# A change to a kernel

A Trainium2 kernel in raw Bass. Each change is traced through the code before it is run; then its result is given, and at the end why.

## The inputs

From the reference program:

~~~python
D_MODEL = 1024
BATCH = 1
SEQ = 1024
DEPTH = 2
N_META = 16
A_HEADS = 8
HEAD_DIM = 64
A_WIDTH = A_HEADS * HEAD_DIM
KV_RANK = 256
IDX_HEADS = 4
IDX_DIM = 64
TOPK_MAX = 256
Q_BLOCK = 128
ROPE_THETA = 500000.0
ROT_DIM = HEAD_DIM // 4
B_HEADS = 8
B_HEAD_DIM = 64
B_WIDTH = B_HEADS * B_HEAD_DIM
DECAY_LORA = 64
AAA_LORA = 64
MV_LORA = 32
GATE_LORA = 160
GN_EPS = 64e-5
FFN_HIDDEN = 4 * D_MODEL
NORM_EPS = 1e-6
A_COLS = A_WIDTH + KV_RANK + IDX_HEADS * IDX_DIM + IDX_DIM + IDX_HEADS
B_COLS = 3 * B_WIDTH + DECAY_LORA + AAA_LORA + GATE_LORA
IN_COLS = A_COLS + B_COLS
kernel_name = "hymba_dsa_rwkv7_hybrid_trunk"
~~~

The reference program's inputs, by name, type and shape:

~~~text
x: float32 [1, 1024, 1024]
meta_tokens: float32 [16, 1024]
norm_mix_pre: float32 [2, 1024]
norm_mix_post: float32 [2, 1024]
norm_ffn_pre: float32 [2, 1024]
norm_ffn_post: float32 [2, 1024]
w_in: float32 [2, 1024, 2916]
mu_shift: float32 [2, 1824]
kv_norm: float32 [2, 256]
w_uk: float32 [2, 256, 64]
w_uv: float32 [2, 256, 64]
idx_k_norm_g: float32 [2, 64]
idx_k_norm_b: float32 [2, 64]
time_w0: float32 [2, 512]
time_w2: float32 [2, 64, 512]
time_a0: float32 [2, 512]
time_a2: float32 [2, 64, 512]
time_g2: float32 [2, 160, 512]
time_k_k: float32 [2, 512]
time_k_a: float32 [2, 512]
time_r_k: float32 [2, 512]
ln_x_w: float32 [2, 512]
ln_x_b: float32 [2, 512]
w_in_vmix: float32 [1, 1024, 32]
mu_vmix: float32 [1, 32]
time_v0: float32 [1, 512]
time_v2: float32 [1, 32, 512]
w_o: float32 [2, 1024, 1024]
w_up: float32 [2, 1024, 4096]
w_down: float32 [2, 4096, 1024]
~~~

## The kernel

This version passes the check below. Parts that the changes do not touch are left out, as marked.

~~~python
from contextlib import ExitStack, contextmanager
import numpy as np
import concourse.bass as bass
from concourse import mybir
F32 = mybir.dt.float32
I32 = mybir.dt.int32
U8 = mybir.dt.uint8
ALU = mybir.AluOpType
ACT = mybir.ActivationFunctionType
P = 128
D = 1024
KT = D // P
SEQ, META = 1024, 16
T = SEQ + META
DEPTH = 2
SLICES, SW = 3, 348
W = SLICES * SW
CH = 64
NCH = -(-T // CH)
ZW = NCH * CH
HEAD = 64
TOPK = 256
KV = 256
FFN = 4 * D
MT_FFN = FFN // P
QB = 128
NQB = -(-T // QB)
FIRST_SEL = TOPK // QB
NSEL = NQB - FIRST_SEL
RING = 4
# ... lines 31 to 36 left out
NZ = 24
# ... lines 38 to 40 left out
UNITS = NZ + KT + MT_FFN + KT * (FFN // D)
# ... lines 42 to 54 left out
ACOL, NA_ = {}, 0
# ... lines 56 to 58 left out
ITEMS = ("u0", "u1", "center", "u2", "kivar", "rot_qi0", "u3", "rot_qi1", "rot_ki", "u4", "u5", "u6", "csq", "u7", "u8",
         "key", "val", "u9", "rot_q0", "rot_q1", "u10", "rot_q2", "rot_q3", "u11", "rot_key",
         *(f"u{n}" for n in range(12, NZ)))
TRI = {name: n % 2 for n, name in enumerate(ITEMS)}
TRI_USES = [sum(t == side for t in TRI.values()) for side in range(2)]
TRI_USE = {name: sum(TRI[m] == TRI[name] for m in ITEMS[:n]) for n, name in enumerate(ITEMS)}
VIRTUAL = [name for name in ITEMS if name[0] != "u"]
ARENA = KT * W + MT_FFN * W
U0, Z0 = 0, KT * W
SC0 = Z0 + NZ * ZW
# ... lines 69 to 75 stand in the diff
X_A0 = Z0 + Z_QI * ZW
X_KK0 = SC0
X_VF0 = X_S0 + 4 * ZW
X_ROWS0 = X_KK0 + 4 * ZW
X_HEADS0 = X_ROWS0 + W
HEADS = 8
HSUM, HSPREAD = 4 * HEADS, 4 * P
# ... lines 83 to 89 stand in the diff
PT0 = SM0 + 4 * W
PTW = 2 * (NQB - 1) * P
assert PT0 + 2 * PTW <= Z0 and NQB * P <= PTW
ATT0 = TAIL0 + 2 * P
QX0 = ATT0 + 4 * P
assert QX0 + P <= TAIL0 + 1048
def chunk_buffers():
# ... lines 97 to 102 left out
    at = {}
    for name, n in sizes.items():
        space = next(s for s in spaces if s[0] + n <= s[1])
        at[name] = space[0]
        space[0] += n
    return at
CB = chunk_buffers()
# ... lines 110 to 155 left out
class Tally:
    def __init__(self, eng, sems, **credit):
        self.eng, self.sems, self.n, self.i, self.per = eng, sems, dict(credit), None, {}
    def value(self, name, more=0):
        n = self.n[name] + more
        return self.i * self.per.get(name, 0) + n if self.i is not None and self.per.get(name, 0) else n
    def next(self, name, more=1):
        self.n[name] = self.n.get(name, 0) + more
        return self.value(name)
# ... lines 165 to 167 left out
    def loop(self, times, **per):
        start = dict(self.n)
        with self.eng.Fori(0, times) as i:
            self.i, self.per = i, per
            for name in per:
                self.n.setdefault(name, 0)
            yield i
            self.i, self.per = None, {}
        for name, n in self.n.items():
            was = start.get(name, 0)
            assert n - was == per.get(name, 0), (name, n - was, per.get(name, 0))
            self.n[name] = was + times * (n - was)
def trunk(nc, h_in, units, small, params, consts, rope, heads, out):
    with ExitStack() as ctx:
        def sb(name, cols, dt=F32):
            return ctx.enter_context(nc.sbuf_tensor(name, [P, cols], dt))
        arena = sb("arena", ARENA)
        ring = sb("ring", RING * D)
# ... lines 186 to 190 left out
        stat = little[:, 7 * NSEL + 4 * NQB:7 * NSEL + 4 * NQB + 20]
        omka = little[:, 7 * NSEL + 4 * NQB + 20:7 * NSEL + 4 * NQB + 24]
        ps = ctx.enter_context(nc.psum_tensor("ps", [P, 8, 512], F32))
        h_dram = nc.dram_tensor("h_scratch", (KT, P, W), F32, kind="Internal").ap()
        att_dram = nc.dram_tensor("att_scratch", (P, 4, W), F32, kind="Internal").ap()
        v_dram = nc.dram_tensor("vfirst_scratch", (4, P, T), F32, kind="Internal").ap()
        names = (
            "dve_done", "act_done",
            "consts_in", "small_in", "h_loaded", "h_stored", "v_stored", "v_in", "att_stored", "att_in",
# ... lines 200 to 206 stand in the diff
            "attn_in", "score_ready", "sm_ready", "prob_ready",
            "pt_ready", "pt_out", "pv_ready", "inv_ready", "att_out", "mask_ready", "mask_spread", "attn_done",
            "lora_in", "lora_ready", "lora_out", "kk_in", "kk_sq", "kk_sums", "kk_max", "kk_inv", "kk_ready", "kk_out", "heads_in",
# ... lines 210 to 212 left out
        S = {n: ctx.enter_context(nc.semaphore(n)) for n in names}
        landed = [ctx.enter_context(nc.semaphore(f"unit_landed{k}")) for k in range(RING)]
        h_landed = [ctx.enter_context(nc.semaphore(f"h_landed{k}")) for k in range(KT)]
        block = ctx.enter_context(nc.Block())
        def tile(base, k=0, n=W, stride=W):
            return arena[:, base + k * stride:base + k * stride + n]
        def four(base, n, stride=ZW):
# ... lines 220 to 228 left out
        def par(l, name, j=0, n=1):
            c = l * NP_ + PCOL[name] + j
            return prm[:, c:c + n]
        def ax(name, a=0, n=None):
            return aux[:, ACOL[name] + a:ACOL[name] + a + (n or AUX[name] - a)]
        def cb(name, n):
            at = CB[name]
            return arena[:, at:at + n] if at < ARENA else ax("cos", at - ARENA, n)
# ... lines 237 to 239 left out
            return ps[:, b, c0:c0 + 4 * n].rearrange("p (g n) -> p g n", g=4)
        def over4(ap):
            return ap.unsqueeze(1).broadcast_to([P, 4, ap.shape[1]])
        ident = const("ident")
        eps_norm, eps_gn = const("eps")[:, 0:1], const("eps")[:, 1:2]
        stage = arena[:, TAIL0:TAIL0 + W]
        rstd = arena[:, TAIL0:TAIL0 + W]
        junk = [arena[:, TAIL0 + 1048 + 264 * j:TAIL0 + 1048 + 264 * (j + 1)].bitcast(U8) for j in range(3)]
        omm = arena[:, TAIL0 + 1840:TAIL0 + 1840 + NZ]
# ... lines 249 to 261 stand in the diff
        pt = lambda u, r: arena[:, PT0 + (u % 2) * PTW + r * (NQB - 1) * P:PT0 + (u % 2) * PTW + PTW]\
            .rearrange("p (b q) -> p b q", q=P)
        rinv = z(Z_KI, 4 * P)
        att_t = arena[:, ATT0:ATT0 + 4 * P].rearrange("p (g q) -> p g q", g=4)
        flat = ps[:, :, :].rearrange("p b n -> p (b n)")
        relu = [arena[:, Z0 + Z_V * ZW + 512 * j:Z0 + Z_V * ZW + 512 * (j + 1)] for j in range(4)]
# ... lines 268 to 276 left out
        def rows(b):
            return min(QB, T - b * QB)
# ... lines 279 to 293 left out
        NLOG = len(logits)
# ... lines 295 to 297 left out
        packed = NQB - 1
        jobs = [(b, g) for b in range(packed) for g in range(4)] + [(packed, 0)]
        SCORES = 2 * (len(jobs) - 1) + 1
        members = lambda b: range(1 if b == packed else 2)
        ends = lambda u: 0 <= u < len(jobs) and (u + 1 == len(jobs) or jobs[u + 1][0] > jobs[u][0])
# ... lines 303 to 305 left out
        turn_at, spread_at, NTURN = {}, {}, 0
        for u in range(len(jobs) + 2):
# ... lines 308 to 310 left out
            if ends(u - 2):
                spread_at[jobs[u - 2][0]] = NTURN
                NTURN += 1
        turn_end = {u: turn_at[u] + len(members(b)) * len(turns(b)) for u, (b, g) in enumerate(jobs)}
        def score_col(u, r):
            if jobs[u][0] < 4:
                return 512 * (2 * (u % 2) + r)
            return 1024 * r
        def score_before(u):
# ... lines 320 to 332 stand in the diff
            def dma(o, i, name):
                nc.gpsimd.dma_start(o, i).then_inc(S[name], 16)
            dma(cst[:, :], consts, "consts_in")
            dma(prm[:, :], params, "consts_in")
# ... lines 337 to 347 stand in the diff
                    dst = z(ORDER[n])[:, 1:W]
                    pool.wait_ge(S["stage_in"], w.next("stage_in"))
                    nc.gpsimd.tensor_tensor(dst, dst, stage[:, 0:W - 1], ALU.add).then_inc(S["z_ready"], 1)
                    w.next("z_ready")
                def rope_on_pool(name, x, j):
                    tmp = rope_tmp[j % 2]
                    pool.wait_ge(S["turned"], w.next("turned"))
                    nc.gpsimd.tensor_tensor(tmp, tmp, ax("sin"), ALU.mult).then_inc(S["pool_done"], 1)
                    w.next("pool_done")
                    nc.gpsimd.tensor_tensor(x, x, ax("cos"), ALU.mult).then_inc(S["pool_done"], 1)
# ... lines 358 to 363 stand in the diff
                rope_on_pool("rot_q1", z(Z_Q + 1), 1)
                add_shifted(10)
                rope_on_pool("rot_q2", z(Z_Q + 2), 2)
# ... lines 367 to 369 left out
                for n in range(12, NZ):
                    add_shifted(n)
                pool.wait_ge(S["z_ready"], w.value("z_ready"))
# ... lines 373 to 375 left out
                for b in range(NQB):
# ... lines 377 to 383 left out
                    pool.wait_ge(S["att_out"], w.next("att_out"))
# ... lines 385 to 387 left out
                pool.wait_ge(S["att_stored"], w.next("att_stored", 16 * NQB))
# ... lines 389 to 392 left out
                dma(head_room, heads, "heads_in")
                dma(four(X_A0, T), att_dram[:, :, 0:T], "att_in")
                if l == 0:
                    pool.wait_ge(S["v_stored"], w.next("v_stored", 64))
                pool.wait_ge(S["mix_ready"], w.next("mix_ready", 5))
                for k in range(KT):
                    dma(h_at(k), h_dram[k] if l else h_in[k], "h_loaded")
# ... lines 400 to 409 stand in the diff
            pool.wait_ge(S["out_stored"], w.next("out_stored", 16 * KT))
        @block.tensor
        def _(pe):
            w = Tally(pe, S)
            mm = nc.tensor.matmul
            def project(count, rhs, first, group=1, ready=None):
                tiles_in = max(2, RING // group)
                visits = tiles_in * group // RING
                with w.loop(count // tiles_in, tile_out=tiles_in) as i:
                    for j in range(tiles_in):
                        pe.wait_ge(S["tile_out"], w.next("tile_out"))
                        b = SLICES * (j % 2)
                        for g in range(group):
                            u = j * group + g
                            pe.wait_ge(landed[u % RING], i * (16 * visits) + 16 * ((first + u) // RING + 1))
                            for k in range(KT):
                                if ready:
                                    pe.wait_ge(S[ready[0]], ready[1] + ready[2][k])
                                for s in range(SLICES):
                                    ins = mm(ps[:, b + s, 0:SW],
                                             ring[:, (u % RING) * D + k * P:(u % RING) * D + (k + 1) * P],
                                             rhs(g * KT + k)[:, slice_(s)],
                                             start=(g == 0 and k == 0), stop=(g == group - 1 and k == KT - 1))
                            ins.then_inc(S["unit_done"], 1)
# ... lines 434 to 445 left out
            def unit(l, n, extra=()):
                name, first = f"u{n}", l * UNITS + n
# ... lines 448 to 452 left out
                for k in range(KT):
# ... lines 454 to 458 left out
                    if k == KT - 1:
                        ins.then_inc(S["unit_done"], 1)
                    for j in extra[2 * k:2 * k + 2]:
                        logit(l, j)
            def logit(l, j):
                b, k0, kn, h = logits[j]
                r, n, at = HEAD * (h % 2), rows(b), l * NLOG + j
                if at >= 2:
                    pe.wait_ge(S["relu_ready"], at - 1)
                mm(ps[0:n, 6 + j % 2, 0:kn], z(Z_QI + h // 2)[r:r + HEAD, b * QB:b * QB + n],
                   z(Z_KI)[r:r + HEAD, k0:k0 + kn], start=True, stop=True).then_inc(S["logit_ready"], 1)
            def turn(l, name, lhs, src):
# ... lines 471 to 473 left out
                for s in range(SLICES):
                    ins = mm(ps[:, b + s, 0:SW], lhs, src[:, slice_(s)], start=True, stop=True)
# ... lines 476 to 481 stand in the diff
                kr = cb4("kr%d" % odd, P)
                kap, rt = kr[:, :, 0:CH], kr[:, :, CH:P]
# ... lines 484 to 487 left out
                def heads(out, lhs, rhs, start=True, stop=True):
# ... lines 489 to 551 left out
            for l in range(DEPTH):
                base = l * UNITS
# ... lines 554 to 621 left out
                for u in range(len(jobs) + 2):
                    if u < len(jobs):
                        b, g = jobs[u]
                        if score_before(u) > 0:
                            pe.wait_ge(S["sm_ready"], l * SCORES + score_before(u))
                        for k0 in range(0, SEL_W[b], 512):
                            kn = min(512, SEL_W[b] - k0)
                            for r in members(b):
                                c = score_col(u, r) + k0
                                if b == packed:
                                    ins = mm(flat[:, c:c + kn], qx, key[:, k0:k0 + kn], start=True, stop=True)
                                else:
                                    h = slice(HEAD * r, HEAD * (r + 1))
                                    ins = mm(flat[:, c:c + kn], z(Z_Q + g)[h, b * QB:(b + 1) * QB],
# ... lines 636 to 641 stand in the diff
                        for r in members(b):
                            pe.wait_ge(S["prob_ready"], w.next("prob_ready"))
                            for k0, kc in turns(b):
                                pe.wait_ge(S["pt_out"], l * NTURN + turned + 1)
                                for kb in range(k0, k0 + kc):
                                    kn = rows(kb)
# ... lines 648 to 652 left out
                    if ends(u - 2):
# ... lines 654 to 656 left out
                        pe.wait_ge(S["pt_out"], l * NTURN + turned + 1)
                        sums = stat[:, 8 * (b % 2):8 * (b % 2) + 8]
                        for g in range(1 if b == packed else 4):
                            for r in range(2):
                                col = 0 if b == packed else 2 * g + r
# ... lines 662 to 679 stand in the diff
                def lora(a, x):
                    nonlocal njob
                    pe.wait_ge(S["lora_out"], w.next("lora_out"))
                    b = SLICES * (njob % 2)
                    for s in range(SLICES):
                        ins = mm(ps[:, b + s, 0:SW], a, x[:, slice_(s)], start=True, stop=True)
# ... lines 686 to 689 left out
                pe.wait_ge(S["lora_out"], w.value("lora_out", 2))
# ... lines 691 to 708 left out
                used = 12 * l
# ... lines 710 to 735 left out
                for g in range(4):
                    if g == 0:
                        pe.wait_ge(S["post_used"], used + 7)
# ... lines 739 to 748 left out
                    pe.wait_ge(S["post_used"], used + 8 + g)
                    for s in range(SLICES):
                        ins = mm(ps[:, s, 0:SW], head_spread(g), head_rows[:, slice_(s)], start=True, stop=True)
                    ins.then_inc(S["spread_ready"], 1)
                pe.wait_ge(S["gate_out"], w.next("gate_out"))
                pe.wait_ge(S["post_used"], used + 12)
                pe.wait_ge(S["att_in"], 16 * (l + 1))
                project(KT, lambda k: tile(X_A0, k, W, ZW) if k < 4 else yv(k - 4), base + NZ,
# ... lines 757 to 765 stand in the diff
            w = Tally(act, S)
            go = nc.scalar.activation
            nc.scalar.sem_inc(S["tile_out"], 2)
            nc.scalar.sem_inc(S["pt_out"], 2)
            nc.scalar.sem_inc(S["lora_out"], 2)
            nc.scalar.sem_inc(S["y_out"], 1)
            for name, n in (("tile_out", 2), ("pt_out", 2), ("lora_out", 2)):
                w.skip(name, n)
            def root(n, b=0):
                act.wait_ge(S["sq_used"], w.value("sq_used", 2))
                go(thirds(rstd), banks(b), ACT.Sqrt, bias=eps_norm, scale=1.0 / n).then_inc(S["root_ready"], 1)
            def squares(count, src, sq, n, b=0, ready=False, landed=False):
                for k in range(count):
                    if landed:
                        act.wait_ge(h_landed[k], 16)
                    if ready:
                        act.wait_ge(S["h_ready"], w.next("h_ready"))
                    act.wait_ge(S["sq_used"], w.next("sq_used"))
                    go(sq[k % 2], src(k), ACT.Square).then_inc(S["sq_ready"], 1)
                root(n, b)
            def copies(count, dst, func=ACT.Copy, group=1):
                with w.loop(count // 2, unit_done=2 * group, tile_out=2) as i:
                    for j in range(2):
                        act.wait_ge(S["unit_done"], w.next("unit_done", group))
                        go(thirds(dst(i * 2 + j)), banks(SLICES * j), func).then_inc(S["tile_out"], 1)
# ... lines 791 to 801 stand in the diff
                    act.wait_ge(S["z_ready"], used)
                go(thirds(stage), banks(tri_bank(name)), ACT.Copy, scale=par(l, "mu", j)).then_inc(tri(name), 1)
                act.wait_ge(tri(name), tri_out(l, name))
                act.sem_inc(S["stage_in"], 1)
            def relus(l, js):
                for j in js:
                    b, k0, kn, h = logits[j]
                    at = l * NLOG + j
                    act.wait_ge(S["logit_ready"], at + 1)
                    if at >= 4:
                        act.wait_ge(S["relu_used"], at - 3)
                    go(relu[j % 4][0:rows(b), 0:kn], ps[0:rows(b), 6 + j % 2, 0:kn], ACT.Relu).then_inc(S["relu_ready"], 1)
            def turned_out(l, name, j):
# ... lines 815 to 817 left out
                go(thirds(rope_tmp[j % 2]), banks(tri_bank(name)), ACT.Copy).then_inc(tri(name), 1)
                act.wait_ge(tri(name), tri_out(l, name))
                act.sem_inc(S["turned"], 1)
# ... lines 821 to 845 left out
            for l in range(DEPTH):
# ... lines 847 to 881 left out
                act.wait_ge(S["virt_done"], virt_at(l, "val"))
                go(thirds(key), banks(tri_bank("key")), ACT.Copy).then_inc(tri("key"), 1)
                c = tri_bank("val")
                go(val[:, 0:8, :], ps[:, c, :].rearrange("p (b d) -> p b d", d=HEAD), ACT.Copy)
                go(val[0:rows(8), 8, :], ps[0:rows(8), c + 1, 0:HEAD], ACT.Copy).then_inc(tri("val"), 1)
# ... lines 887 to 896 left out
                act.wait_ge(S["c_ready"], l + 1)
                for n in range(12, NZ):
                    shifted(l, n)
# ... lines 900 to 913 stand in the diff
                            for k0, kc in turns(b):
                                act.wait_ge(S["pt_ready"], w.next("pt_ready"))
                                kn = rows(k0 + kc - 1)
                                go(pt(u - 1, r)[0:kn, k0:k0 + kc, :],
                                   ps[0:kn, 4 + turned % 2, 0:kc * P].rearrange("p (k q) -> p k q", q=P),
                                   ACT.Copy).then_inc(S["pt_out"], 1)
                                turned += 1
                    if ends(u - 2):
                        n = P if jobs[u - 2][0] == packed else 4 * P
                        act.wait_ge(S["pt_ready"], w.next("pt_ready"))
                        if jobs[u - 2][0]:
# ... lines 925 to 930 stand in the diff
                    go(yv(g), tile(X_KK0, g, W, ZW), ACT.Square).then_inc(S["kk_sq"], 1)
                act.wait_ge(S["attn_done"], w.next("attn_done"))
                go(z(Z_LORA)[0:64], z(Z_LORA)[0:64], ACT.Tanh).then_inc(S["act_done"], 1)
                act.wait_ge(S["act_done"], w.next("act_done"))
                go(z(Z_XG), z(Z_XG), ACT.Sigmoid).then_inc(S["act_done"], 1)
                act.wait_ge(S["act_done"], w.next("act_done"))
                go(z(Z_MISC)[0:32], z(Z_MISC)[0:32], ACT.Sigmoid).then_inc(S["act_done"], 1)
                act.wait_ge(S["act_done"], w.next("act_done"))
                act.sem_inc(S["lora_in"], 1)
                outs = [(dst, name, g) for dst, name in ((X_S0, "w0"), (X_A0, "a0"), (X_Y0, "v0"))[:3 if l else 2]
                        for g in range(4)]
                for j, (dst, name, g) in enumerate(outs):
                    if j == 4:
                        act.wait_ge(S["kk_max"], w.next("kk_max"))
                        go(head_rows, head_rows, ACT.Sqrt).then_inc(S["root_ready"], 1)
                    act.wait_ge(S["lora_ready"], w.next("lora_ready"))
                    go(thirds(tile(dst, g, W, ZW)), banks(SLICES * (j % 2)), ACT.Sigmoid,
                       bias=par(l, name, g), scale=1.0).then_inc(S["lora_out"], 1)
# ... lines 949 to 956 left out
                for g in range(4):
                    act.wait_ge(S["post_used"], 12 * l + g + 1)
                    go(tile(X_KK0, g, W, ZW), yv(g), ACT.Square).then_inc(S["gn_sq"], 1)
                act.wait_ge(S["var_ready"], w.next("var_ready"))
                go(thirds(head_rows), ps[0:HEADS, 0:SLICES, 0:SW], ACT.Sqrt, bias=eps_gn[0:HEADS], scale=1.0 / HEAD)\
                    .then_inc(S["root_ready"], 1)
                for g in range(4):
                    act.wait_ge(S["gate_ready"], w.next("gate_ready"))
                    go(thirds(tile(X_KK0, g, W, ZW)), banks(SLICES), ACT.Copy).then_inc(S["gate_out"], 1)
                copies(KT, lambda k: arena[:, bass.ds(k * W + MIX0, W)])
# ... lines 967 to 978 stand in the diff
        def _(dve):
            v = nc.vector
            for name, n in (("sq_used", 2), ("kk_out", 2), ("s_out", 2)):
                nc.vector.sem_inc(S[name], n)
            w = Tally(dve, S, tile_out=2, s_out=2, y_out=1, kk_out=2)
            def do(ins):
                ins.then_inc(S["dve_done"], 1)
                dve.wait_ge(S["dve_done"], w.next("dve_done"))
            def normed(l, gain):
                dve.wait_ge(S["root_ready"], w.next("root_ready"))
                do(v.reciprocal(rstd, rstd))
                for k in range(KT):
                    v.scalar_tensor_tensor(tile(U0, k), h_at(k), par(l, gain, k), rstd, ALU.mult, ALU.mult)\
                        .then_inc(S["u_ready"], 1)
                w.skip("u_ready", KT)
                dve.wait_ge(S["u_ready"], w.value("u_ready"))
            def sum_squares(src):
                for k in range(KT):
                    dve.wait_ge(S["tile_out"], w.next("tile_out"))
                    do(v.tensor_tensor(sq_one if k else sq_sum, src(k), src(k), ALU.mult))
                    if k:
                        do(v.tensor_tensor(sq_sum, sq_sum, sq_one, ALU.add))
                dve.sem_inc(S["sq_ready"], 1)
            def add_normed(l, src, gain, res):
                dve.wait_ge(S["root_ready"], w.next("root_ready"))
                do(v.reciprocal(rstd, rstd))
                scaled = []
                for k in range(KT + 1):
                    if k < KT:
                        v.scalar_tensor_tensor(src(k), src(k), par(l, gain, k), rstd, ALU.mult, ALU.mult)\
                            .then_inc(S["dve_done"], 1)
                        scaled.append(w.next("dve_done"))
                    if k == 0:
                        dve.wait_ge(S["h_loaded"], res_loaded)
                    else:
                        dve.wait_ge(S["dve_done"], scaled[k - 1])
                        v.tensor_tensor(h_at(k - 1), res(k - 1), src(k - 1), ALU.add).then_inc(S["h_ready"], 1)
                w.skip("h_ready", KT)
                dve.wait_ge(S["h_ready"], w.value("h_ready"))
            def rope(l, name, x, tmp):
                dve.wait_ge(S["virt_done"], virt_at(l, name))
                v.tensor_tensor(thirds(tmp), banks(tri_bank(name)), thirds(ax("sin")), ALU.mult).then_inc(tri(name), 1)
# ... lines 1021 to 1026 stand in the diff
                done = []
                for j, b in enumerate(blocks):
                    n, c = rows(b), slice(b - FIRST_SEL, b - FIRST_SEL + 1)
                    if j >= len(junk):
                        dve.wait_ge(S["dve_done"], done[j - len(junk)])
                    v.tensor_scalar(junk[j % 3][0:n, 0:SEL_W[b]], sc(b)[0:n], trial[0:n, c], None,
                                    ALU.is_ge, ALU.add, accum_out=count[0:n, c]).then_inc(S["dve_done"], 1)
                    done.append(w.next("dve_done"))
                dve.wait_ge(S["dve_done"], done[-1])
# ... lines 1036 to 1083 left out
            def dve_operands(w, i, odd):
                at = bass.ds(i * CH, CH)
# ... lines 1086 to 1147 left out
            for l in range(DEPTH):
# ... lines 1149 to 1205 left out
                for u in range(len(jobs) + 3):
                    if u < len(jobs):
# ... lines 1208 to 1212 left out
                        for r in members(b):
                            at = 16 + 2 * (u % 2) + r
# ... lines 1215 to 1219 left out
                        first, blocks, per_job = {0: (0, [2, 3], 1), 1: (0, [2, 3], 1), 2: (2, [4, 5], 2),
# ... lines 1221 to 1236 left out
                    if ends(u - 1):
                        b = jobs[u - 1][0]
                        sums = stat[:, 8 * (b % 2):8 * (b % 2) + (1 if b == packed else 8)]
# ... lines 1240 to 1257 left out
                        dve.sem_inc(S["att_out"], 1)
# ... lines 1259 to 1297 left out
                v.tensor_tensor(k4, k4, y4, ALU.mult).then_inc(S["dve_done"], 1)
# ... lines 1299 to 1330 left out
                for g in range(4):
# ... lines 1332 to 1334 left out
                    if g == 0:
                        dve.wait_ge(S["root_ready"], w.next("root_ready"))
# ... lines 1337 to 1339 left out
                dve.sem_inc(S["gn_inv"], 1)
# ... lines 1341 to 1343 left out
                dve.sem_inc(S["mix_ready"], 1)
                for g in range(4):
                    y = yv(g)
                    dve.wait_ge(S["spread_ready"], w.next("spread_ready"))
                    v.scalar_tensor_tensor(thirds(y), thirds(y), par(l, "lnw", g), banks(0), ALU.mult, ALU.mult)\
                        .then_inc(S["post_used"], 1)
                    dve.wait_ge(S["post_used"], w.next("post_used"))
                    do(v.scalar_tensor_tensor(y, y, par(l, "lnb", g), bonus(g), ALU.add, ALU.add))
                    dve.wait_ge(S["gate_out"], w.next("gate_out"))
                    v.tensor_tensor(y, y, gate(g), ALU.mult).then_inc(S["mix_ready"], 1)
# ... lines 1354 to 1366 stand in the diff
    import numpy as _np
    import concourse.bacc as _bacc
    from concourse import mybir as _mybir
# ... lines 1370 to 1372 left out
    h = _np.concatenate([f["meta_tokens"], f["x"][0], zeros(W - T, D)], axis=0).T.reshape(KT, P, W)
# ... lines 1374 to 1384 left out
    units = _np.concatenate([blocks(w) for l in range(DEPTH)
                             for w in (columns(l), f["w_o"][l], f["w_up"][l], f["w_down"][l])], axis=0)
    def small(l):
# ... lines 1388 to 1419 left out
~~~

## The check

Each version is built for the chip and then run in the instruction-level simulator with its race detector on. The run must end, and the outputs must be finite and agree with the reference within bounds. A version can fail by a data race, a semaphore race, a deadlock, NaN or inf, wrong values, a read of memory that it has not written, or a refusal by the build. The simulator fills memory that was never written with NaN and refuses most reads of bytes that still belong to an earlier tile.

## Change 1, to the kernel above

~~~diff
--- before.py
+++ after.py
@@ -69,7 +69,16 @@
 SEL_W = [min(P * (b + 1), T) for b in range(NQB)]
 SC_AT = [sum(SEL_W[FIRST_SEL:b]) for b in range(NQB)]
 TAIL0 = SC0 + sum(SEL_W[FIRST_SEL:])
-HID0 = KT * W
+SPLIT, HALF = W // 2, W // 4
+SQUARES = FFN // D
+PRODUCTS = 7
+PAIRS = 2 * SQUARES * KT // 2
+TU0 = KT * W
+HID0 = TU0 + 6 * W
+WS0 = HID0 + KT * W
+TH0 = WS0 + 4 * W
+OUT0 = TH0 + 6 * W
+assert OUT0 + KT * W <= ARENA and 8 * 4 * P <= 4 * W
 assert TAIL0 + 1840 + NZ <= ARENA
 X_S0 = U0
 X_Y0 = Z0 + Z_Q * ZW
@@ -83,7 +92,8 @@
 assert X_VF0 + 3 * T <= Z0 and X_HEADS0 + HSUM + HSPREAD <= ARENA
 MIX0 = Z0 + Z_R * ZW
 H0 = MIX0 + KT * W
-SQ0 = H0 + KT * W
+SQ0 = Z0
+assert WS0 + 4 * W <= H0
 KEY0 = Z0 + Z_C * ZW
 VAL0 = Z0 + (Z_C + 1) * ZW
 SM0 = U0
@@ -200,7 +210,8 @@
             "out_stored",
             "unit_done",
             "tile_out", "z_ready",
-            "sq_ready", "sq_used", "root_ready", "u_ready", "h_ready", "mix_ready", "hid_ready",
+            "sq_ready", "sq_used", "root_ready", "u_ready", "h_ready", "mix_ready",
+            "products", "acc_free", "first_out", "sums_ready", "weights_ready",
             "tri0", "tri1", "virt_done", "stage_in", "omm_ready", "ki_sq", "ki_root", "ki_normed", "csq_ready", "c_root",
             "c_ready", "turned", "roped", "pool_done", "var_ready", "wi_ready",
             "idx_in", "logit_ready", "relu_ready", "relu_used",
@@ -249,13 +260,30 @@
         mask01 = arena[:, TAIL0:TAIL0 + 2 * P]
         h_at = lambda k: tile(H0, k)
         mix_at = lambda k: tile(MIX0, k)
-        f_at = lambda k: tile(U0, k)
+        f_at = lambda k: tile(OUT0, k)
         sq_at = [tile(SQ0, j) for j in range(2)]
         zsq = [z(22), z(23)]
         ki_sq, ki_rstd, c_rstd = z(20), z(21), z(20)
         rope_tmp = [z(16), z(17)]
         sq_sum, sq_one = ax("cos", 0, W), ax("cos", W, W)
-        res_at = lambda k: tile(HID0, k)
+        res_at = lambda k: tile(U0, k)
+        acc_at = lambda n: ps[:, 2 * (n % 4):2 * (n % 4) + 2, 0:HALF]
+        first_of, u_sum = ax("w2a2", 0, SPLIT), ax("w2a2", SPLIT, SPLIT)
+        def side_of(base, k, side):
+            return arena[:, base + k * W + side * SPLIT:base + k * W + (side + 1) * SPLIT]
+        def parts(base, k0, k1, side):
+            return arena[:, base + k0 * W:base + k1 * W].rearrange("p (k n) -> p k n", n=W)[:, :, side * SPLIT:(side + 1) * SPLIT]
+        def t_at(base, i, k0, k1):
+            at = base + (0, 1, None, 2)[i - 1] * 4 * SPLIT
+            return arena[:, at + k0 * SPLIT:at + k1 * SPLIT].rearrange("p (k n) -> p k n", n=SPLIT)
+        def w_sum(p, i):
+            at = WS0 + (p % 2) * 4 * 4 * P + (i - 1) * 4 * P
+            return arena[:, at:at + 4 * P]
+        def pair_slots(q, j):
+            pos = NZ + KT + 2 * j + q * KT
+            return pos, pos % RING, pos % RING + 1
+        halves = lambda ap: ap.rearrange("p (s n) -> p s n", s=2)
+        sums_of = lambda l, q: 5 * ((SQUARES + 1) * l + q)
         key = tile(KEY0)
         val = arena[:, VAL0:VAL0 + NQB * HEAD].rearrange("p (b d) -> p b d", d=HEAD)
         sm = [[tile(SM0, 2 * j + r) for r in range(2)] for j in range(2)]
@@ -320,13 +348,22 @@
             return 2 * (u - 1) if jobs[u][0] < 4 else 2 * u
         @block.sync
         def _(sp):
-            for k in range(RING):
-                sp.dma_start(ring[:, k * D:(k + 1) * D], units[k]).then_inc(landed[k], 16)
-            with sp.Fori(1, DEPTH * UNITS // RING) as i:
-                for k in range(RING):
-                    sp.wait_ge(S["unit_done"], i * RING + (k + 1 - RING))
-                    sp.dma_start(ring[:, k * D:(k + 1) * D],
-                                 units[bass.ds(i * RING + k, 1)].rearrange("a p n -> (a p) n")).then_inc(landed[k], 16)
+            def source(at):
+                l, pos = divmod(at, UNITS)
+                if pos < NZ + KT:
+                    return at
+                q, i = divmod(pos - NZ - KT, 2 * KT)
+                first = l * UNITS + NZ + KT
+                return first + KT * q + i if i < KT else first + MT_FFN + SQUARES * (i - KT) + q
+            for at in range(DEPTH * UNITS):
+                k = at % RING
+                if at >= RING:
+                    l, pos = divmod(at - RING, UNITS)
+                    if pos < NZ + KT:
+                        sp.wait_ge(S["unit_done"], l * (NZ + KT) + pos + 1)
+                    else:
+                        sp.wait_ge(S["products"], PRODUCTS * (l * PAIRS + (pos - NZ - KT) // 2 + 1))
+                sp.dma_start(ring[:, k * D:(k + 1) * D], units[source(at)]).then_inc(landed[k], 16)
         @block.gpsimd
         def _(pool):
             w = Tally(pool, S)
@@ -337,11 +374,15 @@
             for k in range(KT):
                 nc.gpsimd.dma_start(h_at(k), h_in[k]).then_inc(h_landed[k], 16)
             for l in range(DEPTH):
-                dma(ax("w2a2", 0, NA_ - 2 * W), small[l], "small_in")
                 if l:
                     for k in range(KT):
                         pool.wait_ge(S["h_ready"], w.next("h_ready"))
+                        if k == 0:
+                            dma(ax("w2a2", 0, NA_ - 2 * W), small[l], "small_in")
                         dma(h_dram[k], h_at(k), "h_stored")
+                else:
+                    dma(ax("w2a2", 0, NA_ - 2 * W), small[l], "small_in")
+                if l:
                     pool.wait_ge(S["h_stored"], w.next("h_stored", 16 * KT))
                 dma(ax("cos", 0, 2 * W), rope, "small_in")
                 def add_shifted(n):
@@ -358,6 +399,20 @@
                     pool.wait_ge(S["pool_done"], w.next("pool_done"))
                     nc.gpsimd.tensor_tensor(x, x, tmp, ALU.add).then_inc(S["roped"], 1)
                     w.next("roped")
+                def weight_sums(l, q, j):
+                    p = l * PAIRS + q * KT // 2 + j
+                    pos, a, b = pair_slots(q, j)
+                    quarter = lambda k, right: ring[:, k * D + right * 4 * P:k * D + (right + 1) * 4 * P]
+                    for k in (a, b):
+                        pool.wait_ge(landed[k], 16 * ((l * UNITS + pos) // RING + 1))
+                    if p >= 2:
+                        pool.wait_ge(S["products"], PRODUCTS * (p - 1))
+                    for i, x, y, op in ((1, quarter(b, 0), quarter(b, 1), ALU.add),
+                                        (2, w_sum(p, 1), quarter(a, 0), ALU.subtract),
+                                        (3, quarter(a, 0), quarter(b, 0), ALU.subtract),
+                                        (4, quarter(a, 1), w_sum(p, 2), ALU.subtract)):
+                        nc.gpsimd.tensor_tensor(w_sum(p, i), x, y, op).then_inc(S["weights_ready"], 1)
+                        pool.wait_ge(S["weights_ready"], w.next("weights_ready"))
                 pool.wait_ge(S["small_in"], 32 * (l + 1))
                 add_shifted(3)
                 rope_on_pool("rot_q0", z(Z_Q), 0)
@@ -400,10 +455,14 @@
                 for k in range(KT):
                     pool.wait_ge(S["h_ready"], w.next("h_ready"))
                     dma(h_dram[k], h_at(k), "h_stored")
-                pool.wait_ge(S["h_stored"], w.next("h_stored", 16 * KT))
-                pool.wait_ge(S["unit_done"], (l + 1) * UNITS - (FFN // D - 1))
-                for k in range(KT):
-                    dma(res_at(k), h_dram[k], "h_loaded")
+                for q in range(2 * SQUARES):
+                    for j in range(KT // 2):
+                        weight_sums(l, q, j)
+                    if q == 2 * SQUARES - 2:
+                        pool.wait_ge(S["h_stored"], w.next("h_stored", 16 * KT))
+                        pool.wait_ge(S["products"], PRODUCTS * (l * PAIRS + (2 * SQUARES - 1) * KT // 2))
+                        for k in range(KT):
+                            dma(res_at(k), h_dram[k], "h_loaded")
             for k in range(KT):
                 pool.wait_ge(S["h_ready"], w.next("h_ready"))
                 dma(out[k], h_at(k), "out_stored")
@@ -476,6 +535,40 @@
                 ins.then_inc(S["virt_done"], 1)
             def out_of(l, name):
                 pe.wait_ge(tri(name), tri_out(l, name))
+            def seven(l, q, j):
+                p = l * PAIRS + q * KT // 2 + j
+                pos, a, b = pair_slots(q, j)
+                raw, t = (U0, TU0) if q % 2 == 0 else (HID0, TH0)
+                have = sums_of(l, 0 if q % 2 == 0 else 1 + q // 2)
+                quarter = lambda k, right: ring[:, k * D + right * 4 * P:k * D + (right + 1) * 4 * P]
+                upper, lower = (lambda k, side: side_of(raw, k, side)), (lambda k, side: side_of(raw, 4 + k, side))
+                t_ = lambda i: (lambda k: t_at(t, i, k, k + 1)[:, 0])
+                fresh = j == 0 and (q == 0 or q % 2 == 1)
+                def product(i, lhs, rhs, sums=0, weights=0, ready=None):
+                    n = PRODUCTS * p + i
+                    if n >= 4:
+                        pe.wait_ge(S["acc_free"], n - 3)
+                    if fresh and sums:
+                        pe.wait_ge(S["sums_ready"], have + sums)
+                    if weights:
+                        pe.wait_ge(S["weights_ready"], 4 * p + weights)
+                    for k in range(KT // 2):
+                        if ready:
+                            pe.wait_ge(S["u_ready"], ready + k)
+                        for s in range(2):
+                            ins = mm(acc_at(n)[:, s], lhs[:, k * P:(k + 1) * P], rhs(k)[:, s * HALF:(s + 1) * HALF],
+                                     start=(k == 0), stop=(k == KT // 2 - 1))
+                    ins.then_inc(S["products"], 1)
+                for k in (a, b):
+                    pe.wait_ge(landed[k], 16 * ((l * UNITS + pos) // RING + 1))
+                first = 2 * KT * l + KT + 1 if fresh and q == 0 else None
+                product(0, quarter(a, 0), lambda k: upper(k, 0), sums=1 if q else 0, ready=first)
+                product(1, quarter(a, 1), lambda k: lower(k, 0), sums=2, ready=first and first + 4)
+                product(2, w_sum(p, 2), t_(2), sums=3, weights=2)
+                product(3, w_sum(p, 3), lambda k: upper(k, 1), sums=4, weights=3)
+                product(4, w_sum(p, 1), t_(1), weights=1)
+                product(5, quarter(b, 1), t_(4), sums=5)
+                product(6, w_sum(p, 4), lambda k: lower(k, 1), weights=4)
             def pe_chunk(w, odd):
                 bh, kh, vh, m, mt, x, off, bm, akt, s_, u_, lb, lk = (
                     cb4(n) for n in ("bh", "kh", "vh", "m", "mt", "x", "off", "bm", "akt", "s", "u", "lb", "lk"))
@@ -636,6 +729,18 @@
                                              key[h, k0:k0 + kn], start=True, stop=True)
                                 if k0 + kn == SEL_W[b]:
                                     ins.then_inc(S["score_ready"], 1)
+                    if 2 <= u:
+                        b, g = jobs[u - 2]
+                        if g == 0 and b >= 2:
+                            pe.wait_ge(S["att_out"], l * NQB + b - 1)
+                        pe.wait_ge(S["pt_out"], 2 + l * NTURN + turn_end[u - 2])
+                        for kb in range(b + 1):
+                            kn = rows(kb)
+                            for r in range(2):
+                                ins = mm(ps[HEAD * r:HEAD * (r + 1), 6 + b % 2, g * P:(g + 1) * P], val[0:kn, kb, :],
+                                         pt(u, 0 if b == packed else r)[0:kn, kb, :], start=(kb == 0), stop=(kb == b))
+                        if ends(u - 2):
+                            ins.then_inc(S["pv_ready"], 1)
                     if 1 <= u <= len(jobs):
                         b, g = jobs[u - 1]
                         turned = turn_at[u - 1]
@@ -662,18 +767,6 @@
                                 ins = mm(ps[HEAD * r:HEAD * (r + 1), 4 + turned % 2, g * P:(g + 1) * P],
                                          sums[:, col:col + 1].broadcast_to([P, HEAD]), ident, start=True, stop=True)
                         ins.then_inc(S["pt_ready"], 1)
-                    if 2 <= u:
-                        b, g = jobs[u - 2]
-                        if g == 0 and b >= 2:
-                            pe.wait_ge(S["att_out"], l * NQB + b - 1)
-                        pe.wait_ge(S["pt_out"], 2 + l * NTURN + turn_end[u - 2])
-                        for kb in range(b + 1):
-                            kn = rows(kb)
-                            for r in range(2):
-                                ins = mm(ps[HEAD * r:HEAD * (r + 1), 6 + b % 2, g * P:(g + 1) * P], val[0:kn, kb, :],
-                                         pt(u, 0 if b == packed else r)[0:kn, kb, :], start=(kb == 0), stop=(kb == b))
-                        if ends(u - 2):
-                            ins.then_inc(S["pv_ready"], 1)
                 pe.wait_ge(S["pt_out"], 2 + (l + 1) * NTURN)
                 pe.wait_ge(S["lora_in"], w.next("lora_in"))
                 njob = 0
@@ -757,9 +850,9 @@
                         ready=("mix_ready", 5 * l, (1, 1, 1, 1, 2, 3, 4, 5)))
                 norm_sums(1, [sq_sum])
                 norm_sums(KT, sq_at)
-                project(MT_FFN, lambda k: tile(U0, k), base + NZ + KT, ready=("u_ready", 2 * KT * l + KT, range(1, KT + 1)))
-                pe.wait_ge(S["hid_ready"], w.next("hid_ready"))
-                project(KT, lambda k: tile(HID0, k), base + NZ + KT + MT_FFN, group=FFN // D)
+                for q in range(2 * SQUARES):
+                    for j in range(KT // 2):
+                        seven(l, q, j)
                 norm_sums(1, [sq_sum])
         @block.scalar
         def _(act):
@@ -791,11 +884,11 @@
                         w.skip("tile_out", 1)
             def plain(l, n):
                 name = f"u{n}"
-                act.wait_ge(S["unit_done"], l * UNITS + n + 1)
+                act.wait_ge(S["unit_done"], l * (NZ + KT) + n + 1)
                 go(thirds(z(ORDER[n])), banks(tri_bank(name)), ACT.Copy).then_inc(tri(name), 1)
             def shifted(l, n):
                 name, j = f"u{n}", ORDER[n]
-                act.wait_ge(S["unit_done"], l * UNITS + n + 1)
+                act.wait_ge(S["unit_done"], l * (NZ + KT) + n + 1)
                 go(thirds(z(j)), banks(tri_bank(name)), ACT.Copy, scale=omm[:, j:j + 1])
                 used = l * NSHIFT + shifted_before(n)
                 if used:
@@ -900,14 +993,6 @@
                 w.skip("unit_done", NZ)
                 turned = 0
                 for u in range(len(jobs) + 2):
-                    if u < len(jobs):
-                        b, g = jobs[u]
-                        for r in members(b):
-                            c = 8 * (b % 2) + 2 * g + r
-                            x, at = sm[u % 2][r][:, 0:SEL_W[b]], 16 + 2 * (u % 2) + r
-                            act.wait_ge(S["sm_ready"], w.next("sm_ready"))
-                            go(x, x, ACT.Exp, scale=-1.0, bias=stat[:, at:at + 1],
-                               accum_out=stat[:, c:c + 1]).then_inc(S["prob_ready"], 1)
                     if 1 <= u <= len(jobs):
                         b, g = jobs[u - 1]
                         for r in members(b):
@@ -925,6 +1010,14 @@
                             act.wait_ge(S["att_out"], l * NQB + jobs[u - 2][0])
                         go(rinv[:, 0:n], ps[:, 4 + turned % 2, 0:n], ACT.Copy).then_inc(S["pt_out"], 1)
                         turned += 1
+                    if u < len(jobs):
+                        b, g = jobs[u]
+                        for r in members(b):
+                            c = 8 * (b % 2) + 2 * g + r
+                            x, at = sm[u % 2][r][:, 0:SEL_W[b]], 16 + 2 * (u % 2) + r
+                            act.wait_ge(S["sm_ready"], w.next("sm_ready"))
+                            go(x, x, ACT.Exp, scale=-1.0, bias=stat[:, at:at + 1],
+                               accum_out=stat[:, c:c + 1]).then_inc(S["prob_ready"], 1)
                 w.skip("pt_out", turned)
                 for g in range(4):
                     act.wait_ge(S["kk_in"], w.next("kk_in"))
@@ -967,12 +1060,11 @@
                 w.skip("sq_used", 1)
                 root(D)
                 squares(KT, h_at, sq_at, D, ready=True)
-                early = MT_FFN // 2
-                assert HID0 + early * W <= H0
-                copies(early, lambda k: arena[:, bass.ds(k * W + HID0, W)], ACT.Relu)
-                act.wait_ge(S["h_stored"], w.next("h_stored", 16 * KT * (1 if l == 0 else 2)))
-                copies(MT_FFN - early, lambda k: arena[:, bass.ds(k * W + (HID0 + early * W), W)], ACT.Relu)
-                copies(KT, lambda k: arena[:, bass.ds(k * W + U0, W)], group=FFN // D)
+                for p in range(l * PAIRS, (l + 1) * PAIRS):
+                    act.wait_ge(S["products"], PRODUCTS * p + 1)
+                    if p:
+                        act.wait_ge(S["acc_free"], PRODUCTS * (p - 1) + 3)
+                    go(halves(first_of), acc_at(PRODUCTS * p), ACT.Copy).then_inc(S["first_out"], 1)
                 w.skip("sq_used", 1)
                 root(D)
         @block.vector
@@ -1021,6 +1113,70 @@
                 do(v.tensor_tensor(x, x, ax("cos"), ALU.mult))
                 dve.wait_ge(tri(name), tri_out(l, name))
                 do(v.tensor_tensor(x, x, tmp, ALU.add))
+            def operand_sums(raw, t, i, k0, k1, last=True):
+                b11, b12 = parts(raw, k0, k1, 0), parts(raw, k0, k1, 1)
+                b21, b22 = parts(raw, 4 + k0, 4 + k1, 0), parts(raw, 4 + k0, 4 + k1, 1)
+                if i == 1:
+                    ins = v.tensor_tensor(t_at(t, 1, k0, k1), b12, b11, ALU.subtract)
+                elif i == 2:
+                    ins = v.tensor_tensor(t_at(t, 2, k0, k1), b22, t_at(t, 1, k0, k1), ALU.subtract)
+                elif i == 3:
+                    ins = v.tensor_tensor(b12, b22, b12, ALU.subtract)
+                else:
+                    ins = v.tensor_tensor(t_at(t, 4, k0, k1), b21, t_at(t, 2, k0, k1), ALU.subtract)
+                do(ins)
+                if last:
+                    dve.sem_inc(S["sums_ready"], 1)
+            def quarters(l, q, j):
+                p = l * PAIRS + q * KT // 2 + j
+                base = HID0 if q % 2 == 0 else OUT0
+                c = [[halves(side_of(base, 2 * j + k, side)) for side in range(2)] for k in range(2)]
+                n = PRODUCTS * p
+                m1, m2, m6, m7, m5, m4, m3 = (acc_at(n + i) for i in range(PRODUCTS))
+                first, u = halves(first_of), halves(u_sum)
+                def add(o, x, y, used=0):
+                    do(v.tensor_tensor(o, x, y, ALU.add))
+                    if used:
+                        dve.sem_inc(S["acc_free"], used)
+                def rectified(x):
+                    do(v.scalar_tensor_tensor(x, x, 0.0, x, ALU.max, ALU.mult))
+                def squared(k):
+                    do(v.tensor_tensor(sq_sum if (j, k) == (0, 1) else sq_one, f_at(2 * j + k), f_at(2 * j + k), ALU.mult))
+                    if (j, k) != (0, 1):
+                        do(v.tensor_tensor(sq_sum, sq_sum, sq_one, ALU.add))
+                fresh = q % 2 == 0 or q == 1
+                if not fresh:
+                    dve.wait_ge(S["products"], n + 1)
+                    add(c[0][0], c[0][0], m1)
+                dve.wait_ge(S["products"], n + 2)
+                dve.wait_ge(S["first_out"], p + 1)
+                add(c[0][0], first if fresh else c[0][0], m2, 2)
+                if q % 2 == 0:
+                    rectified(c[0][0])
+                dve.wait_ge(S["products"], n + 3)
+                add(c[0][1] if fresh else u, first, m6, 1)
+                if not fresh:
+                    add(c[0][1], c[0][1], u)
+                dve.wait_ge(S["products"], n + 4)
+                add(u, c[0][1] if fresh else u, m7, 1)
+                if not fresh:
+                    add(c[1][1], c[1][1], u)
+                    add(c[1][0], c[1][0], u)
+                dve.wait_ge(S["products"], n + 5)
+                add(c[1][1], u if fresh else c[1][1], m5)
+                add(c[0][1], c[0][1], m5, 1)
+                dve.wait_ge(S["products"], n + 6)
+                add(c[1][0], u if fresh else c[1][0], m4, 1)
+                if q % 2 == 0:
+                    rectified(arena[:, base + (2 * j + 1) * W:base + (2 * j + 2) * W])
+                if q == 2 * SQUARES - 1:
+                    squared(1)
+                dve.wait_ge(S["products"], n + 7)
+                add(c[0][1], c[0][1], m3, 1)
+                if q % 2 == 0:
+                    rectified(c[0][1])
+                if q == 2 * SQUARES - 1:
+                    squared(0)
             count, pos, best, cand, trial, acc, one_ = (sel[:, j * NSEL:(j + 1) * NSEL] for j in range(7))
             best_i, cand_i, acc_i, trial_i, ones_i = (a.bitcast(I32) for a in (best, cand, acc, trial, one_))
             def count_ge(blocks):
@@ -1354,13 +1510,31 @@
                 sum_squares(mix_at)
                 res_loaded = w.next("h_loaded", 16 * KT)
                 add_normed(l, mix_at, "mix_post", h_at)
-                normed(l, "ffn_pre")
-                with w.loop(MT_FFN, tile_out=1, dve_done=1) as i:
-                    dve.wait_ge(S["tile_out"], w.next("tile_out"))
-                    x = arena[:, bass.ds(i * W + HID0, W)]
-                    do(v.tensor_tensor(x, x, x, ALU.mult))
-                dve.sem_inc(S["hid_ready"], 1)
-                sum_squares(f_at)
+                dve.wait_ge(S["root_ready"], w.next("root_ready"))
+                do(v.reciprocal(rstd, rstd))
+                for k in range(KT):
+                    v.scalar_tensor_tensor(tile(U0, k), h_at(k), par(l, "ffn_pre", k), rstd, ALU.mult, ALU.mult)\
+                        .then_inc(S["u_ready"], 1)
+                    w.next("u_ready")
+                    if k == KT // 2 - 1:
+                        dve.wait_ge(S["u_ready"], w.value("u_ready"))
+                        dve.sem_inc(S["sums_ready"], 1)
+                        operand_sums(U0, TU0, 1, 0, 4)
+                dve.wait_ge(S["u_ready"], w.value("u_ready"))
+                for i in (2, 3, 4):
+                    operand_sums(U0, TU0, i, 0, 4)
+                for q in range(2 * SQUARES):
+                    for j in range(KT // 2):
+                        quarters(l, q, j)
+                        if q % 2 == 0 and j == 1:
+                            if q == 0:
+                                dve.wait_ge(S["h_stored"], 16 * KT * (1 + 2 * l))
+                            dve.sem_inc(S["sums_ready"], 1)
+                            operand_sums(HID0, TH0, 1, 0, 4)
+                        if q % 2 == 0 and j >= 2:
+                            for i in (2, 3, 4):
+                                operand_sums(HID0, TH0, i, 2 * j - 4, 2 * j - 2, last=j == 3)
+                dve.sem_inc(S["sq_ready"], 1)
                 res_loaded = w.next("h_loaded", 16 * KT)
                 add_normed(l, f_at, "ffn_post", res_at)
 def kernel(**inputs):
~~~

### Trace

1. Hunks in order.
- Constants: adds SPLIT=522, HALF=261, TU0, WS0, TH0 and OUT0; HID0 moves to TU0+6W and SQ0 to Z0.
- Names: `hid_ready` goes; `products`, `acc_free`, `first_out`, `sums_ready` and `weights_ready` come.
- Views: f_at at OUT0, res_at at U0, acc_at on bank pairs, first_of/u_sum in aux.
- SP: unrolled loads in a new unit order.
- Pool: small load moved, weight_sums added, residual reload moved.
- PE: `seven` replaces the two FFN projects; PV moves ahead of the transposes.
- ACT: unit_done counts change, exp moves to the end of the trip, FFN copies become the first_of copy.
- DVE: operand_sums, quarters and the FFN sequence.

2. Space. W=1044, Z0=TU0=8352, HID0=14616, WS0=22968, TH0=27144, OUT0=33408, and OUT0+8W=41760=ARENA. The assert holds exactly. ZW=1088 and SC0=8352+24*1088=34464. SEL_W[2:] is 384+512+640+768+896+1024+1040=5264, so TAIL0=39728. That puts rstd at 39728..40772, inside OUT0's range; step 9 returns to this.

3. Ring. Unit at position pos waits for the use of at-4: `unit_done` of l*32+pos+1, or `products` of 7*(pair+1). For l=0 and at=36, the old pos is 32, so the wait is 7, the end of pair 0. Could Pool still be reading those slots? Product 6 waits weights 4p+4, so seven products imply that all four weight sums have ended. `pair_slots(0,0)` gives pos 32, slots 0 and 1; the landed wait is 16*(32//4+1)=144, the ninth load of slot 0. It agrees. The last pair, q=7 and j=3, has pos 94 and slots 2 and 3; layer 1 continues at unit 96. The unit_done count of NZ+KT=32 per layer matches removal of the FFN projects.

4. Attention order. PE at trip u now does PV(u-2) before transposes(u-1). PV needs turn_end[u-2], whose ACT copies are in ACT trip u-1, before exp(u-1). Exp(u) in turn needs DVE sm_ready(u), and PE scores(u) precede PV in its trip. Does this form a cycle? PE trip u transposes need exp(u-1), which ACT issued at the end of trip u-1, before waiting for trip u's transposes. No cycle appears; parts of the DVE loop are left out.

5. Accumulators. acc_at(n) is bank pair n%4. Product n>=4 waits acc_free n-3. DVE frees two after m2, then one each for m6, m7, m5, m4 and m3: seven in total. Product 4 waits for 1, given after m2; product 5 waits for 2; product 7 waits for 4, freed after m7 at index 3. Thus the pair being overwritten has been consumed. Is the ACT read of m1 included? DVE waits `first_out` p+1 before m2's add and its two frees, so yes. ACT's next write of first_of waits 7(p-1)+3, the count after the m6 add, its last reader.

6. The same m1 from the other side: which engines read it, and when? ACT executes, for every p,
`act.wait_ge(S["products"], PRODUCTS * p + 1)` then `go(halves(first_of), acc_at(PRODUCTS * p), ACT.Copy)`. DVE executes, for a non-fresh pair, `dve.wait_ge(S["products"], n + 1)` then `add(c[0][0], c[0][0], m1)`, with n=7p. Fresh is `q % 2 == 0 or q == 1`. For q=0, 1 and 2 DVE does not read m1 at all. The first non-fresh q is 3: l=0, j=0, p=12, n=84. Both engines wait for products 85 and read acc_at(84), pair 0, banks 0 and 1, all 128 partitions.

7. Could another wait separate them? ACT also waits acc_free 7*11+3=80. DVE raised that while finishing pair 11, before reaching pair 12. The `first_out` wait of DVE comes only after its m1 add. ACT has no wait on dve_done or on a count raised by that add. DVE's previous pair finishes after m3 (product 84), near when product 85 ends, so the reads may overlap in time. The Trainium skill's PSUM page says two engines on one bank and 32-partition quadrant collide, with ScalarE read against VectorE read included, and that hardware does not arbitrate. This is an unordered PSUM bank conflict, repeated at q=3, 5 and 7.

8. Operand legality of the neighbours. The m1 add has one PSUM input and one SBUF input; m2 likewise. weight_sums read only the ring and arena, legal for Pool, with waits between dependent sums. Matmul outputs are 261 columns, within a bank. TH0 may overlap h, but DVE waits h_stored 128 (layer 1: 384) before writing it. res_at(U0) is reloaded after products 7*(7*4)=196, when q=6 has ended and q=7 reads HID0, not U0. HID0 is rewritten at q=2 only after products of q=2, which follow q=1 on PE. These close.

9. rstd again. f_at(6) is 39672..40716 and f_at(7) is 40716..41760. After the last quarters, `root(D)` writes rstd at 39728..40772. It is ordered through sq_ready and the norm sums, but replaces columns 56.. of f_at(6) and the first 56 of f_at(7). No printed line moves rstd. add_normed then scales f_at(6) in place while reading rstd, and k=7 reads that rstd again. Between those instructions DVE waits only for scaled[5]. The VectorE page states that DRAIN does not make a same-engine read after write safe, so this is a second unordered access, with wrong values even if it were ordered.

10. The aux scratch. first_of and u_sum take 1044 columns of aux, counted from the start of w2a2. The next small load now waits for the layer's first final h_ready, after all quarters, so it does not overwrite live scratch. Whether the aux region exceeds 1044 columns depends on left-out widths.

11. Weighing. The layout clash corrupts f_at(6) and f_at(7) on every schedule, but first at the end of layer 0, and there it also carries an unordered read. Before it, at pair 12, ACT and DVE read the same bank with no order. A race detector meets the unordered access before any output comparison. The forecast is a data race, a PSUM bank conflict first, with wrong values as the alternative if read-read conflicts and same-engine overlaps are not reported.

Verdict before the run: it fails with a data race (chance of passing: 3 in 100).

### Result

The version failed with a data race.

~~~text
RaceCondition: Single-core race (core 0)
READ(arena) without proper synchronization with prior op WRITE(arena) which is DVE instruction #1667, but this READ is only synchronized with DVE instructions through #1666.
Prior Instruction I-23455 : DVE TensorTensor wait:S[products]>=27 out=[dt.float32@arena_set+21924:[[41760, 128], [1, 522]]] in=[dt.float32@aux_set+522:[[4008, 128], [1, 522]], dt.float32@ps_set+2048:[[4096, 128], [512, 2], [1, 261]]] op=AluOpType.add  update:S[dve_done]++1
Current Instruction I-8485 :  PE Matmult out=[dt.float32@ps_set+1024:[[4096, 128], [1, 261]]] in=[dt.float32@arena_set+21924:[[41760, 128], [1, 261]], dt.float32@ring_set+896:[[4096, 128], [1, 128]]] start_tensor_calc=False stop_tensor_calc=True tile_size=(128, 128) tile_position=(0, 0) 
~~~

## Trying a fix

The write is DVE's `add(c[1][0], u, m4)` at products 27: n=21, q=0, j=3, tile 7 of HID0 at 14616+7*1044=21924. The reader is PE's product 1 at q=1 (bank 2, ring+896, k=3). It waits only sums `have`+2=7, raised after j=1, when tiles 4 to 7 are unfinished; its acc_free wait, 26, ends at the m5 add, #1666. The line at fault is `product(1, ..., sums=2, ...)`. At odd q it must wait for `have`+3, raised after all lower tiles are rectified; at q=0, u_ready covers them. That wait already exists, so no new signal is needed. Steps 7 and 9 found two other faults, mended too: DVE must pass `first_out` before it reads m1, and the last root must avoid f_at(6) and f_at(7). TU0+2W is free by then.

~~~diff
--- before.py
+++ after.py
@@ -268,4 +268,5 @@
         sq_sum, sq_one = ax("cos", 0, W), ax("cos", W, W)
         res_at = lambda k: tile(U0, k)
+        out_rstd = arena[:, TU0 + 2 * W:TU0 + 3 * W]
         acc_at = lambda n: ps[:, 2 * (n % 4):2 * (n % 4) + 2, 0:HALF]
         first_of, u_sum = ax("w2a2", 0, SPLIT), ax("w2a2", SPLIT, SPLIT)
@@ -564,5 +565,5 @@
                 first = 2 * KT * l + KT + 1 if fresh and q == 0 else None
                 product(0, quarter(a, 0), lambda k: upper(k, 0), sums=1 if q else 0, ready=first)
-                product(1, quarter(a, 1), lambda k: lower(k, 0), sums=2, ready=first and first + 4)
+                product(1, quarter(a, 1), lambda k: lower(k, 0), sums=3 if q else 2, ready=first and first + 4)
                 product(2, w_sum(p, 2), t_(2), sums=3, weights=2)
                 product(3, w_sum(p, 3), lambda k: upper(k, 1), sums=4, weights=3)
@@ -865,7 +866,7 @@
             for name, n in (("tile_out", 2), ("pt_out", 2), ("lora_out", 2)):
                 w.skip(name, n)
-            def root(n, b=0):
+            def root(n, b=0, into=rstd):
                 act.wait_ge(S["sq_used"], w.value("sq_used", 2))
-                go(thirds(rstd), banks(b), ACT.Sqrt, bias=eps_norm, scale=1.0 / n).then_inc(S["root_ready"], 1)
+                go(thirds(into), banks(b), ACT.Sqrt, bias=eps_norm, scale=1.0 / n).then_inc(S["root_ready"], 1)
             def squares(count, src, sq, n, b=0, ready=False, landed=False):
                 for k in range(count):
@@ -1067,5 +1068,5 @@
                     go(halves(first_of), acc_at(PRODUCTS * p), ACT.Copy).then_inc(S["first_out"], 1)
                 w.skip("sq_used", 1)
-                root(D)
+                root(D, into=out_rstd)
         @block.vector
         def _(dve):
@@ -1092,11 +1093,11 @@
                         do(v.tensor_tensor(sq_sum, sq_sum, sq_one, ALU.add))
                 dve.sem_inc(S["sq_ready"], 1)
-            def add_normed(l, src, gain, res):
+            def add_normed(l, src, gain, res, scale=rstd):
                 dve.wait_ge(S["root_ready"], w.next("root_ready"))
-                do(v.reciprocal(rstd, rstd))
+                do(v.reciprocal(scale, scale))
                 scaled = []
                 for k in range(KT + 1):
                     if k < KT:
-                        v.scalar_tensor_tensor(src(k), src(k), par(l, gain, k), rstd, ALU.mult, ALU.mult)\
+                        v.scalar_tensor_tensor(src(k), src(k), par(l, gain, k), scale, ALU.mult, ALU.mult)\
                             .then_inc(S["dve_done"], 1)
                         scaled.append(w.next("dve_done"))
@@ -1146,9 +1147,9 @@
                         do(v.tensor_tensor(sq_sum, sq_sum, sq_one, ALU.add))
                 fresh = q % 2 == 0 or q == 1
+                dve.wait_ge(S["first_out"], p + 1)
                 if not fresh:
                     dve.wait_ge(S["products"], n + 1)
                     add(c[0][0], c[0][0], m1)
                 dve.wait_ge(S["products"], n + 2)
-                dve.wait_ge(S["first_out"], p + 1)
                 add(c[0][0], first if fresh else c[0][0], m2, 2)
                 if q % 2 == 0:
@@ -1537,5 +1538,5 @@
                 dve.sem_inc(S["sq_ready"], 1)
                 res_loaded = w.next("h_loaded", 16 * KT)
-                add_normed(l, f_at, "ffn_post", res_at)
+                add_normed(l, f_at, "ffn_post", res_at, out_rstd)
 def kernel(**inputs):
     import numpy as _np
~~~

Count 8 follows every lower-tile write on DVE, and of PE's products DVE needs only ones that PE has already issued, so this wait forms no cycle. The last root now writes 10440 to 11484: its old T2 readers end with q=6, res_at ends at 8352, and layer 1's squares end at 10440. The m1 reads become ordered. The main risk is a later fault that the first race hid, in the aux scratch, the layer boundary or left-out lines. Chance of passing: 77 in 100.

The patched version passed the check.

The run confirms the patched version as a whole in the simulator; it was not run on a chip. By the code the patch cures the fault. At odd q, product 1 now also waits for T2 and the lower tiles' last side-1 add, which it does not read; product 2 waited for that count already. No run tested the `first_out` or `out_rstd` hunks alone.

## Why change 1 failed

The rule is the message's and the code's: the read needs a wait that covers its last writer, in-place `rectified` included. Before the change the down projection waited `hid_ready`, which DVE raised only after all the squaring. The staged `sums_ready` replaced it without covering the lower tiles for product 1. By the code a chip may multiply unfinished activations, so harm is possible there; not run.

The trace in hindsight. The forecast of a data race was right. The cause was wrong: no step tested `sums_ready` for q=1. Step 11 is false in "a PSUM bank conflict first": an unordered read already stands at pair 4, before the bank conflict at pair 12. Step 8's "These close" covers the overwriting of HID0 at q=2, but not the reads at odd q of what the even q before it wrote there. Step 5's counts are right, yet `acc_free` 26 stops two writes short of what product 1 reads in tile 7: the m4 add and the `rectified` after it. The arithmetic of steps 6, 7 and 9 recounts correctly; the first run reached neither of their faults, and the patched version has neither. Since no run had them without the first race, whether the check would report them is open. Step 4 rests partly on left-out DVE lines. The patched version passes with the new attention order in place, which agrees with that step's conclusion.

To carry over. When one all-done semaphore is replaced by a staged count, list every increment in order and check, for each operand half, that the awaited number, or another wait before the read, follows the last write, in-place rectification included.
